# A change to a kernel

A Trainium2 kernel in Tile. Each change is traced through the code before it is run; then its result is given, and at the end why.

## The inputs

From the reference program:

~~~python
D_MODEL = 2048
BATCH = 1
SEQ = 256
DEPTH = 2
N_MIXERS = 2
N_RWKV_LAYERS = (DEPTH + 1) // 2
N_DIFF_LAYERS = DEPTH // 2
NORM_EPS = 1e-6
RWKV_HEAD = 64
RWKV_HEADS = D_MODEL // RWKV_HEAD
RWKV_WIDTH = RWKV_HEADS * RWKV_HEAD
DECAY_LORA = 96
ICLR_LORA = 96
GN_EPS = 64e-5
N_SHIFT_PATHS = 6
DIFF_HEAD = 64
DIFF_HEADS = D_MODEL // (2 * DIFF_HEAD)
DIFF_WIDTH = DIFF_HEADS * 2 * DIFF_HEAD
SUBLN_EPS = 1e-5
Q_BLOCK = 128
kernel_name = "rwkv7_diffattn_interleaved_trunk"
_drawn_inputs = setup_inputs
def setup_inputs(seed: int = 0) -> dict:
    key = jax.random.key(seed)
    ks = jax.random.split(key, 24)
    nr, nd = N_RWKV_LAYERS, N_DIFF_LAYERS
    D = D_MODEL
    n = jax.random.normal
    return {
        "x": n(ks[0], (BATCH, SEQ, D), jnp.float32),
        "norm_w": 1.0 + 0.02 * n(ks[1], (DEPTH, D), jnp.float32),
        "rwkv_mu": jax.random.uniform(ks[2], (nr, N_SHIFT_PATHS, D), jnp.float32),
        "rwkv_w_in": n(ks[3], (nr, D, 4 * RWKV_WIDTH), jnp.float32) * D ** -0.5,
        "rwkv_w0": n(ks[4], (nr, D), jnp.float32) - 1.0,
        "rwkv_w1": n(ks[5], (nr, D, DECAY_LORA), jnp.float32) * D ** -0.5,
        "rwkv_w2": n(ks[6], (nr, DECAY_LORA, D), jnp.float32) * (0.1 * DECAY_LORA ** -0.5),
        "rwkv_a0": 0.1 * n(ks[7], (nr, D), jnp.float32),
        "rwkv_a1": n(ks[8], (nr, D, ICLR_LORA), jnp.float32) * D ** -0.5,
        "rwkv_a2": n(ks[9], (nr, ICLR_LORA, D), jnp.float32) * (0.1 * ICLR_LORA ** -0.5),
        "rwkv_k_k": 0.85 + 0.05 * n(ks[10], (nr, D), jnp.float32),
        "rwkv_k_a": 1.0 + 0.05 * n(ks[11], (nr, D), jnp.float32),
        "rwkv_r_k": 0.1 * n(ks[12], (nr, RWKV_HEADS, RWKV_HEAD), jnp.float32),
        "rwkv_ln_w": 1.0 + 0.02 * n(ks[13], (nr, D), jnp.float32),
        "rwkv_ln_b": 0.01 * n(ks[14], (nr, D), jnp.float32),
        "rwkv_w_out": n(ks[15], (nr, RWKV_WIDTH, D), jnp.float32) * RWKV_WIDTH ** -0.5,
        "diff_w_in": n(ks[16], (nd, D, 4 * DIFF_WIDTH), jnp.float32) * D ** -0.5,
        "diff_lambda": 0.1 * n(ks[17], (nd, 4, DIFF_HEAD), jnp.float32),
        "diff_subln_w": 1.0 + 0.02 * n(ks[18], (nd, 2 * DIFF_HEAD), jnp.float32),
        "diff_w_out": n(ks[19], (nd, DIFF_WIDTH, D), jnp.float32) * DIFF_WIDTH ** -0.5,
        "final_norm_w": 1.0 + 0.02 * n(ks[20], (D,), jnp.float32),
    }
def setup_inputs(seed=0):
    import zlib
    import numpy as np
    out = dict(_drawn_inputs(seed))
    spreads = {}
    factors = {'rwkv_w1': 8.0,
     'rwkv_w2': 8.0,
     'rwkv_k_k': 7.46,
     'rwkv_ln_w': 5.66,
     'rwkv_ln_b': 8.0,
     'diff_lambda': 4.499,
     'diff_subln_w': 8.0,
     'final_norm_w': 2.882}
    for name, (base, spread) in spreads.items():
        noise = np.random.default_rng([zlib.crc32(name.encode()), seed]).standard_normal(out[name].shape)
        drawn = base * np.exp(spread * noise) if base else spread * noise
        out[name] = __import__('jax').numpy.asarray(drawn.astype(out[name].dtype))
    for name, factor in factors.items():
        out[name] = (out[name] * factor).astype(out[name].dtype)
    return out
~~~

## The kernel

This version passes the check below. Parts that the changes do not touch are left out, as marked.

~~~python
import math
from contextlib import ExitStack
import concourse.bass as bass
import concourse.tile as tile
from concourse import mybir
from concourse.masks import make_identity
from concourse._compat import with_exitstack
F32 = mybir.dt.float32
F32R = mybir.dt.float32r
AF = mybir.ActivationFunctionType
ALU = mybir.AluOpType
AX = mybir.AxisListType
P = 128
D = 2048
T = 256
NT = T // P
KT = D // P
C = 64
NCH = T // C
NG = 4
NPG = 4
LORA = 96
DECAY_HALF = 0.5 * math.exp(-0.5)
NORM_EPS = 1e-6
GN_EPS = 64e-5
SUBLN_EPS = 1e-5
LAMBDA_INIT = 0.8 - 0.6 * math.exp(-0.3 * 1)
N_DIFF_HEADS = 16
MASKED = 1e30
@with_exitstack
def rwkv_diff_trunk(ctx, tc, x, norm_w, mu, w_in, w0, w1, w2, a0, a1, a2, k_k, k_a, r_k, ln_w, ln_b,
                    w_out, d_w_in, d_lam, d_subw, d_w_out, fin_w, out):
    nc = tc.nc
    base = ctx.enter_context(tc.tile_pool(name="base", bufs=1))
    stage = ExitStack()
    pools = {"cur": stage.enter_context(tc.tile_pool(name="start", bufs=1))}
    psp = ctx.enter_context(tc.tile_pool(name="psp", bufs=1, space=bass.MemoryType.PSUM))
    dr = ctx.enter_context(tc.tile_pool(name="dr", bufs=1, space=bass.MemoryType.DRAM))
    uid = [0]
    def S(shape, tag, bufs=1, dt=F32):
        uid[0] += 1
        return base.tile(shape, dt, name=f"{tag}_{uid[0]}", tag=tag, bufs=bufs)
    def L(shape, tag, bufs=1, dt=F32):
        uid[0] += 1
        return pools["cur"].tile(shape, dt, name=f"{tag}_{uid[0]}", tag=tag, bufs=bufs)
    def next_stage(name):
        stage.close()
        pools["cur"] = stage.enter_context(tc.tile_pool(name=name, bufs=1))
    def G():
        uid[0] += 1
        return psp.tile([P, 512], F32, name=f"gm_{uid[0]}", tag="gm", bufs=3)
    def I():
        uid[0] += 1
        return psp.tile([P, 512], F32, name=f"in_{uid[0]}", tag="in", bufs=5)
    V, A, PE, DMA = nc.vector, nc.scalar, nc.tensor, nc.sync
    mm = PE.matmul
# ... lines 57 to 82 left out
    ind = S([P, 2], "ind")
    nc.gpsimd.memset(ind, 0.0)
    nc.gpsimd.memset(ind[0:64, 0:1], 1.0)
    nc.gpsimd.memset(ind[64:128, 1:2], 1.0)
    mask = S([P, 2, C], "mask")
    nc.gpsimd.memset(mask, 1.0)
# ... lines 89 to 95 left out
    for h in range(2):
# ... lines 97 to 100 left out
        m = mtri[64 * h:64 * h + 32, h, :]
        V.tensor_scalar(m, m, -1.0, None, op0=ALU.add)
    zid = S([P, 16, 32], "zid")
    zid1 = L([P, 16, 32], "zid1")
# ... lines 105 to 116 left out
    odd = L([P, 1], "odd")
    V.tensor_reduce(odd, dup, axis=AX.X, op=ALU.add)
    V.tensor_tensor(zid1, zid1, zid, op=ALU.subtract)
    V.scalar_tensor_tensor(zid, zid1, odd, zid, op0=ALU.mult, op1=ALU.add)
    pps = I()
    PE.transpose(out=pps[:, 0:128], in_=prm, identity=ident)
# ... lines 123 to 125 left out
    omu = S([P, 96], "omu")
    V.tensor_scalar(omu, par[:, 32:128], -1.0, 1.0, op0=ALU.mult, op1=ALU.add)
    der = S([P, 16 * 5 + 1], "der")
    kkc = par[:, 128:144]
    rkc = par[:, 160:176]
    nkk, hkk, hka, oka, ha0 = (der[:, 16 * i:16 * i + 16] for i in range(5))
    subw = der[:, 80:81]
    V.tensor_scalar(nkk, kkc, -1.0, None, op0=ALU.mult)
    V.tensor_scalar(hkk, kkc, 0.5, None, op0=ALU.mult)
    V.tensor_scalar(hka, par[:, 144:160], 0.5, None, op0=ALU.mult)
    V.tensor_scalar(oka, par[:, 144:160], -0.5, 1.0, op0=ALU.mult, op1=ALU.add)
    V.tensor_scalar(ha0, par[:, 176:192], 0.5, None, op0=ALU.mult)
    V.tensor_scalar(subw, par[:, 192:193], 0.5 * (1.0 - LAMBDA_INIT), None, op0=ALU.mult)
    def rms_scale(ss, n, tag):
        r = S([P, ss.shape[1]], tag)
        A.activation(r, ss, AF.Sqrt, bias=eps[:, 0:1], scale=1.0 / n)
        V.reciprocal(r, r)
        return r
    def wtile(w, k0, c0):
        with tc.high_priority(offset=100000):
            raw = S([P, 2, 512], "wraw", 3)
            DMA.dma_start(raw, w[k0 * P:(k0 + 2) * P, c0:c0 + 512].rearrange("(k p) c -> p k c", p=P))
            hi = S([P, 2, 512], "whi", 3, F32R)
            A.copy(hi, raw)
            lo = S([P, 2, 512], "wlo", 3, F32R)
            V.tensor_tensor(lo, raw, hi.bitcast(F32), op=ALU.subtract)
        return hi, lo
    def gemm_tok(xs, w, k0, c0):
        ps = [G(), G()]
        n = len(xs)
        for kp in range(0, n, 2):
            hi, lo = wtile(w, k0 + kp, c0)
            for i in range(2):
                xk = xs[kp + i]
                for t in range(NT):
                    sl = slice(t * P, (t + 1) * P)
                    first, last = kp + i == 0, kp + i == n - 1
                    mm(ps[t], xk[:, 0, sl], hi[:, i, :], start=first, stop=False)
                    mm(ps[t], xk[:, 0, sl], lo[:, i, :], start=False, stop=False)
                    mm(ps[t], xk[:, 1, sl], hi[:, i, :], start=False, stop=last)
        return ps
    def gemm_ch(xs, w, k0, c0):
        ps = [G(), G()]
        n = len(xs)
        for kp in range(0, n, 2):
            hi, lo = wtile(w, k0 + kp, c0)
            for i in range(2):
                xk = xs[kp + i]
                for b in range(4):
                    o = ps[b // 2][:, (b % 2) * T:(b % 2 + 1) * T]
                    sl = slice(b * P, (b + 1) * P)
                    first = kp + i == 0 and b % 2 == 0
                    last = kp + i == n - 1 and b % 2 == 1
                    mm(o, hi[:, i, sl], xk[:, 0, :], start=first, stop=False)
                    mm(o, hi[:, i, sl], xk[:, 1, :], start=False, stop=False)
                    mm(o, lo[:, i, sl], xk[:, 0, :], start=False, stop=last)
        return ps
    ss0 = S([P, NT], "ss0")
    ht = S([P, KT, T + 1], "big")
    V.memset(ht[:, :, 0:1], 0.0)
    for t in range(NT):
        sq = L([P, D], "sq")
        A.activation(sq, xin[:, t, :], AF.Square, accum_out=ss0[:, t:t + 1])
    rs0 = rms_scale(ss0, D, "rs0")
    for t in range(NT):
        V.tensor_scalar(xin[:, t, :], xin[:, t, :], rs0[:, t:t + 1], None, op0=ALU.mult)
    for kp in range(0, KT, 2):
        ps = I()
        for i in range(2):
# ... lines 195 to 197 left out
        for i in range(2):
            if i == 0:
                A.activation(ht[:, kp + i, 1:T + 1], ps[:, i * T:(i + 1) * T], AF.Copy,
                             scale=par[:, kp + i:kp + i + 1])
            else:
                V.tensor_scalar(ht[:, kp + i, 1:T + 1], ps[:, i * T:(i + 1) * T], par[:, kp + i:kp + i + 1], None,
                                op0=ALU.mult)
    def mix(path, k):
        col = path * 16 + k
        m1 = S([P, T], "mx1", 2)
        A.activation(m1, ht[:, k, 1:T + 1], AF.Copy, scale=omu[:, col:col + 1])
        xs = S([P, T], "mx2", 2)
        V.scalar_tensor_tensor(xs, ht[:, k, 0:T], par[:, 32 + col:33 + col], m1, op0=ALU.mult, op1=ALU.add)
        return xs
    def split(src, scale, scale_ap=None, xk=None):
        if xk is None:
            xk = S([P, 2, T], "xs", 18, F32R)
        s = scale if scale_ap is None else scale_ap
        A.activation(xk[:, 0, :], src, AF.Copy, scale=s)
        V.scalar_tensor_tensor(xk[:, 1, :], src, s, xk[:, 0, :].bitcast(F32), op0=ALU.mult, op1=ALU.subtract)
        return xk
    def mix_split(path):
        tiles = []
        for k in range(KT):
            xs = mix(path, k)
            xk = S([P, 2, T], "xs", 18, F32R)
            A.copy(xk[:, 0, :], xs)
            V.tensor_tensor(xk[:, 1, :], xs, xk[:, 0, :].bitcast(F32), op=ALU.subtract)
            tiles.append(xk)
        return tiles
    tw = S([LORA + 1, T], "tw")
    ta = S([LORA, T], "ta")
    nc.gpsimd.memset(tw[LORA:LORA + 1, :], 1.0)
    for path, wl, dst in ((1, w1s, tw), (4, a1s, ta)):
        ps = I()
        for k in range(KT):
            xs = mix(path, k)
            mm(ps[0:LORA, 0:T], wl[:, k, :], xs, start=(k == 0), stop=(k == KT - 1))
        if path == 1:
            A.activation(dst[0:LORA, :], ps[0:LORA, 0:T], AF.Tanh)
        else:
            V.tensor_copy(dst, ps[0:LORA, 0:T])
    next_stage("rwkv")
    bdt = [L([P, NCH, P], f"bdt{i}") for i in range(1)]
    kdt = [L([P, NCH, P], f"kdt{i}") for i in range(1)]
    vd = [L([P, NPG, P], f"vd{i}") for i in range(2)]
    ud = L([P, NPG, P], "ud")
    sd = L([P, NPG, P], "sd")
    zf = L([P, NPG * NCH, C], "zf")
    for t_ in bdt + kdt + vd + [ud, sd, zf]:
        nc.gpsimd.memset(t_, 0.0)
    rd = dr.tile([KT, P, T], F32, name="rd")
    vdr = dr.tile([T, D], F32, name="vdr")
    xs_r = mix_split(0)
    for j in range(NG):
        ps = gemm_ch(xs_r, w_in[0], 0, 512 * j)
        for i in range(2):
            ev = L([P, 512], "y", 8)
            A.copy(ev, ps[i])
            DMA.dma_start(rd[4 * j + 2 * i:4 * j + 2 * i + 2].rearrange("b p t -> p b t"),
                          ev.rearrange("p (b t) -> p b t", b=2))
    xs_v = mix_split(3)
    for j in range(NG):
        ps = gemm_tok(xs_v, w_in[0], 0, 2 * D + 512 * j)
        for t in range(NT):
            ev = L([P, 512], "y", 8)
            A.copy(ev, ps[t])
            DMA.dma_start(vdr[t * P:(t + 1) * P, 512 * j:512 * j + 512], ev)
    xs_k = mix_split(2)
    kt_ = S([P, KT, T], "acc")
    ys = {}
    bon = {}
    def chunks(ap):
        return ap.rearrange("p (c t) -> p c t", c=NCH)
    def prep(j):
        w2s = L([LORA + 1, 512], "w2s")
        DMA.dma_start(w2s[0:LORA, :], w2[0, :, 512 * j:512 * j + 512])
        DMA.dma_start(w2s[LORA:LORA + 1, :], w0[0:1, 512 * j:512 * j + 512])
        a2s = L([LORA, 512], "a2s")
        DMA.dma_start(a2s, a2[0, :, 512 * j:512 * j + 512])
        th = L([P, NT, 512], "th")
        for t in range(NT):
            ps = I()
            mm(ps, tw[:, t * P:(t + 1) * P], w2s, start=True, stop=True)
            A.activation(th[:, t, :], ps, AF.Tanh, scale=0.5)
        V.tensor_scalar(th, th, 1.0, None, op0=ALU.add)
        nb = I()
        nbv = nb[:, 0:32].rearrange("p (e t q h) -> p e t q h", e=2, t=NT, q=NPG)
        for q in range(NPG):
            b = 4 * j + q
            sq = L([P, T], "sq", 2)
            A.activation(sq, kt_[:, b, :], AF.Square, scale=kkc[:, b:b + 1])
            for t in range(NT):
                mm(nbv[:, 0, t, q, :], sq[:, t * P:(t + 1) * P], ind, start=True, stop=True)
        rn = L([P, NT, NPG, 2], "rn", 2)
        V.tensor_scalar(rn, nbv[:, 0], 1e-24, None, op0=ALU.max)
        V.reciprocal(rn, rn)
        rns = L([P, NPG, NCH], "rns", 2)
        for h in range(2):
            for e in range(2):
                V.tensor_copy(rns[64 * h:64 * h + 64].rearrange("p q (t e) -> p q t e", e=2)[:, :, :, e],
                              rn[64 * e:64 * e + 64, :, :, h].rearrange("p t q -> p q t"))
        dcy = L([P, NPG, NCH - 1], "dcy", 2)
        ws = L([P, NPG, NCH, C], "ws")
        art, gks, gbr, bks = [], [], [], []
        bps = I()
        bpv = bps[:, 0:16].rearrange("p (t q h) -> p t q h", t=NT, q=NPG)
        for q in range(NPG):
            b = 4 * j + q
            kb = kt_[:, b, :]
            rt = L([P, T], "rt", 1)
            DMA.dma_start(rt, rd[b])
            zps = I()
            mm(zps[:, 0:T], a2s[:, q * P:(q + 1) * P], ta, start=True, stop=True)
            ti = L([P, T], "ti", 1)
            A.activation(ti, zps[:, 0:T], AF.Tanh, bias=ha0[:, b:b + 1], scale=0.5)
            lps = I()
            for t in range(NT):
                mm(lps[:, 130 * t:130 * t + 130], th[:, t, q * P:(q + 1) * P], mtri.rearrange("p h j -> p (h j)"),
                   start=True, stop=True)
            pp = L([P, NCH, 65], "pp", 1)
            pi = L([P, NCH, 65], "pi", 1)
            A.activation(pp.rearrange("p c j -> p (c j)"), lps[:, 0:260], AF.Exp, scale=-DECAY_HALF)
            A.activation(pi.rearrange("p c j -> p (c j)"), lps[:, 0:260], AF.Exp, scale=DECAY_HALF)
            V.tensor_tensor(dcy[:, q, :], pp[:, 0:3, 64], pi[:, 1:4, 0], op=ALU.mult)
            e2 = L([P, T], "e2", 1)
            V.scalar_tensor_tensor(chunks(e2), chunks(ti), 1.0, pi[:, :, 1:65], op0=ALU.add, op1=ALU.mult)
            kf = L([P, T], "kf", 1)
            A.activation(kf, ti, AF.Identity, bias=oka[:, b:b + 1], scale=hka[:, b:b + 1])
            V.tensor_tensor(kf, kf, kb, op=ALU.mult)
            ar = L([P, NCH, 2, C], "art", 4)
            V.scalar_tensor_tensor(ar[:, :, 0, :], chunks(kb), nkk[:, b:b + 1], pp[:, :, 0:64], op0=ALU.mult,
                                   op1=ALU.mult)
            V.tensor_tensor(ar[:, :, 1, :], chunks(rt), pp[:, :, 1:65], op=ALU.mult)
            bd, kd = bdt[0], kdt[0]
            for h in range(2):
                s = slice(64 * h, 64 * h + 64)
                V.scalar_tensor_tensor(bd[s, :, s], chunks(kb)[s], hkk[s, b:b + 1], chunks(e2)[s], op0=ALU.mult,
                                       op1=ALU.mult)
                V.tensor_tensor(kd[s, :, s], chunks(kf)[s], pi[s, :, 1:65], op=ALU.mult)
            pr = L([P, T], "sq", 2)
            V.scalar_tensor_tensor(pr, rt, rkc[:, b:b + 1], kf, op0=ALU.mult, op1=ALU.mult)
            for t in range(NT):
                mm(bpv[:, t, q, :], pr[:, t * P:(t + 1) * P], ind, start=True, stop=True)
            gb = I()
            gk = I()
            for src, ps in ((bd, gb), (kd, gk)):
                for c in range(NCH):
                    mm(ps[:, c * P:(c + 1) * P], src[:, c, :], ar[:, c, :, :].rearrange("p a t -> p (a t)"),
                       start=True, stop=True)
            gkm = L([P, NCH, 2, C], "gkm", 4)
            V.tensor_tensor(gkm.rearrange("p c a t -> p c (a t)"), gk.rearrange("p (c t) -> p c t", c=NCH),
                            mask.rearrange("p a t -> p (a t)").unsqueeze(1).broadcast_to([P, NCH, P]), op=ALU.mult)
            gbm = L([P, NCH, C], "gbm", 4)
            gbv = gb.rearrange("p (c a t) -> p c a t", c=NCH, a=2)
            V.tensor_tensor(gbm, gbv[:, :, 1, :], mask[:, 1, :].unsqueeze(1).broadcast_to([P, NCH, C]), op=ALU.mult)
            V.tensor_tensor(ws[:, q], gbv[:, :, 0, :], rns[:, q, :].unsqueeze(2).broadcast_to([P, NCH, C]),
                            op=ALU.mult)
            bk = L([P, NCH, 2, C], "bks", 4)
            for e, src in ((0, bd), (1, kd)):
                tp = I()
                tpv = tp.rearrange("p (c n) -> p c n", c=NCH)
                for c in range(NCH):
                    PE.transpose(out=tpv[:, c, :], in_=src[:, c, :], identity=ident)
                A.copy(bk[0:64, :, e, :], tpv[0:64, :, 0:64])
                V.tensor_copy(bk[64:128, :, e, :], tpv[64:128, :, 64:128])
            art.append(ar)
            gks.append(gkm)
            gbr.append(gbm)
            bks.append(bk)
        bo = L([P, NT, NPG, 2], "bon", 3)
        V.tensor_copy(bo, bpv)
        bon[j] = bo
        return dict(art=art, gk=gks, gb=gbr, bk=bks, ws=ws, rns=rns, dcy=dcy)
    def inverse(j, g):
        ws = g["ws"].rearrange("p q c t -> p (q c) t")
        wp = L([P, 32, 32], "wp")
        for q in range(4):
            s = slice(32 * q, 32 * q + 32)
            o = 32 * (q % 2)
            V.transpose(out=wp[s], in_=ws[s, :, o:o + 32].rearrange("p c t -> p t c").unsqueeze(2)
                        .broadcast_to([32, 32, 2, 16]))
        zp = L([P, 16, 32], "zp")
        V.tensor_copy(zp, zid)
        for t in range(31, 0, -1):
            c0 = t // 2
            n = 16 - c0
            tmp = L([P, 136], "itmp", 1)
            tv = tmp[:, 0:n * t].rearrange("p (n i) -> p n i", n=n)
            V.tensor_tensor(tv, wp[:, t, 0:t].unsqueeze(1).broadcast_to([P, n, t]),
                            zp[:, c0:16, t:t + 1].broadcast_to([P, n, t]), op=ALU.mult)
            V.tensor_tensor(zp[:, c0:16, 0:t], zp[:, c0:16, 0:t], tv, op=ALU.add)
        for q in range(4):
            s = slice(32 * q, 32 * q + 32)
            o = 32 * (q % 2)
            V.transpose(out=zf[s, :, o:o + 32].rearrange("p c (k d) -> p k d c", d=2), in_=zp[s])
        zt = L([P, 16, 32], "zp")
        for q in (0, 2):
            s = slice(32 * q, 32 * q + 32)
            V.transpose(out=zt[s], in_=zf[s, :, 0:32])
        m1p = I()
        m1 = L([P, 16, 32], "wp")
        for pc in range(16):
            for h in range(2):
                s, d = slice(64 * h, 64 * h + 32), slice(64 * h + 32, 64 * h + 64)
                mm(m1p[d, pc * 32:pc * 32 + 32], ws[s, pc, 32:64], zt[s, pc, :], start=True, stop=True)
        A.copy(m1[32:64], m1p[32:64].rearrange("p (c t) -> p c t", c=16))
        V.tensor_copy(m1[96:128], m1p[96:128].rearrange("p (c t) -> p c t", c=16))
        zps = I()
        for pc in range(16):
            for h in range(2):
                s, d = slice(64 * h, 64 * h + 32), slice(64 * h + 32, 64 * h + 64)
                mm(zps[s, pc * 32:pc * 32 + 32], m1[d, pc, :], zf[d, pc, 32:64], start=True, stop=True)
        A.copy(zf[0:32, :, 32:64], zps[0:32].rearrange("p (c t) -> p c t", c=16))
        V.tensor_copy(zf[64:96, :, 32:64], zps[64:96].rearrange("p (c t) -> p c t", c=16))
    def scan(j, g):
        y = [L([P, 512], "y", 8) for _ in range(NT)]
        prev = None
        for c in range(NCH):
            vt, ut = vd[c % 2], ud
            vsrc = vdr[c * C:(c + 1) * C, 512 * j:512 * j + 512].rearrange("s (q h n) -> s q h n", q=NPG, h=2)
            for h in range(2):
                s = slice(64 * h, 64 * h + 64)
                DMA.dma_start(vt[s, :, s], vsrc[:, :, h, :])
            xy = I()
            xyv = xy.rearrange("p (q n) -> p q n", q=NPG)
            for q in range(NPG):
                mm(xyv[:, q, :], g["gk"][q][:, c].rearrange("p a t -> p (a t)"), vt[:, q, :], start=(q == 0),
                   stop=False)
            if c > 0:
                for q in range(NPG):
                    mm(xyv[:, q, :], g["art"][q][:, c].rearrange("p a t -> p (a t)"), sd[:, q, :], start=False,
                       stop=False)
            mm(xy[0:64, 0:2], zeros, zeros[:, 0:2], start=False, stop=True)
            xs = L([P, NPG, C], "xsc", 2)
            A.copy(xs[0:64], xyv[0:64, :, 0:64])
            V.tensor_copy(xs[64:128], xyv[0:64, :, 64:128])
            us = I()
            usv = us[:, 0:256].rearrange("p (q n) -> p q n", q=NPG)
            for q in range(NPG):
                for h in range(2):
                    s = slice(64 * h, 64 * h + 64)
                    mm(usv[s, q, :], zf[s, q * NCH + c, :], xs[s, q, :], start=True, stop=True)
            for h in range(2):
                s = slice(64 * h, 64 * h + 64)
                V.tensor_tensor(ut[s, :, s], usv[s], g["rns"][s, :, c:c + 1].broadcast_to([64, NPG, C]), op=ALU.mult)
            for q in range(NPG):
                mm(xyv[64:128, q, :], g["gb"][q][:, c, :], ut[:, q, :], start=False, stop=(q == NPG - 1))
            if c < NCH - 1:
                ds_ = I()
                dsv = ds_[:, 0:256].rearrange("p (q n) -> p q n", q=NPG)
                for e, op in ((1, vt), (0, ut)):
                    for q in range(NPG):
                        for h in range(2):
                            s = slice(64 * h, 64 * h + 64)
                            mm(dsv[s, q, :], g["bk"][q][s, c, e, :], op[s, q, s], start=(e == 1 and q == 0),
                               stop=(e == 0 and q == NPG - 1))
                st = L([P, NPG, C], "st", 2)
                dbc = g["dcy"][:, :, c:c + 1].broadcast_to([P, NPG, C])
                if prev is None:
                    V.tensor_tensor(st, dsv, dbc, op=ALU.mult)
                else:
                    V.tensor_tensor(st, dsv, prev, op=ALU.add)
                    V.tensor_tensor(st, st, dbc, op=ALU.mult)
                A.copy(sd[0:64, :, 0:64], st[0:64])
                V.tensor_copy(sd[64:128, :, 64:128], st[64:128])
                prev = st
            p0 = 64 * (c % 2)
            A.copy(y[c // 2][p0:p0 + 64, :], xy[64:128, :])
        ys[j] = y
    for j in range(NG):
        ps = gemm_ch(xs_k, w_in[0], 0, D + 512 * j)
        for i in range(2):
            A.copy(kt_[:, 4 * j + 2 * i:4 * j + 2 * i + 2, :].rearrange("p b t -> p (b t)"), ps[i])
        g = prep(j)
        inverse(j, g)
        scan(j, g)
    xs_g = mix_split(5)
    pw = S([P, 8, 512], "big")
    def bc_heads(ap, n=8):
        return ap.unsqueeze(2).broadcast_to([P, n, 512 // n])
    def post(j, gps):
        lnw, lnb, sq = pw[:, 0], pw[:, 1], pw[:, 2]
        DMA.dma_start(lnw, ln_w[0:1, 512 * j:512 * j + 512].broadcast_to([P, 512]))
        DMA.dma_start(lnb, ln_b[0:1, 512 * j:512 * j + 512].broadcast_to([P, 512]))
        outs = []
        for t in range(NT):
            gt = pw[:, 3 + t]
            A.activation(gt, gps[t], AF.Tanh, scale=0.5)
            V.scalar_tensor_tensor(gt, gt, 1.0, gps[t], op0=ALU.add, op1=ALU.mult)
            y = ys[j][t]
            yv = y.rearrange("p (h n) -> p h n", h=8)
            mn = L([P, 8], "mn", 2)
            V.tensor_reduce(mn, yv, axis=AX.X, op=ALU.add)
            V.tensor_scalar(mn, mn, -1.0 / 64, None, op0=ALU.mult)
            V.tensor_tensor(yv, yv, bc_heads(mn), op=ALU.add)
            A.activation(sq, y, AF.Square)
            vr = L([P, 8], "vr", 2)
            V.tensor_reduce(vr, sq.rearrange("p (h n) -> p h n", h=8), axis=AX.X, op=ALU.add)
            A.activation(vr, vr, AF.Sqrt, bias=eps[:, 1:2], scale=1.0 / 64)
            V.reciprocal(vr, vr)
            V.tensor_tensor(yv, yv, bc_heads(vr), op=ALU.mult)
            V.tensor_tensor(y, y, lnw, op=ALU.mult)
            vn = pw[:, 5 + t]
            DMA.dma_start(vn, vdr[t * P:(t + 1) * P, 512 * j:512 * j + 512])
            vnv = vn.rearrange("p (h n) -> p h n", h=8)
            V.tensor_tensor(vnv, vnv, bc_heads(bon[j][:, t].rearrange("p q h -> p (q h)")), op=ALU.mult)
            V.tensor_tensor(vn, vn, lnb, op=ALU.add)
            V.tensor_tensor(y, y, vn, op=ALU.add)
            V.tensor_tensor(y, y, gt, op=ALU.mult)
            outs.append(y)
        return outs
    def to_k(outs):
        tiles = []
        for kp in range(2):
            ps = I()
            for i in range(2):
                for t in range(NT):
                    PE.transpose(out=ps[:, i * T + t * P:i * T + (t + 1) * P],
                                 in_=outs[t][:, (2 * kp + i) * P:(2 * kp + i + 1) * P], identity=ident)
            for i in range(2):
                tiles.append(split(ps[:, i * T:(i + 1) * T], 0.5))
        return tiles
    for j in range(NG):
        gps = gemm_tok(xs_g, w_in[0], 0, 3 * D + 512 * j)
        ys[j] = post(j, gps)
    acc = S([P, NT, D], "acc")
    for t in range(NT):
        DMA.dma_start(acc[:, t, :], xr[:, t, :])
    ss1 = S([P, NT, 4], "ss1")
    xt = []
    for half in range(2):
        for cb in range(4):
            if cb == 0:
                yt = to_k(ys[2 * half]) + to_k(ys[2 * half + 1])
                if half == 1:
                    next_stage("diff")
            ps = gemm_tok(yt, w_out[0], 8 * half, 512 * cb)
            for t in range(NT):
                a = acc[:, t, 512 * cb:512 * cb + 512]
                V.tensor_tensor(a, ps[t], a, op=ALU.add)
                if half == 1:
                    sq = L([P, 512], "psq", 1)
                    A.activation(sq, a, AF.Square, accum_out=ss1[:, t, cb:cb + 1])
            if half == 1:
                for kp in range(2):
                    tp = I()
                    for i in range(2):
                        k = 4 * cb + 2 * kp + i
                        for t in range(NT):
                            PE.transpose(out=tp[:, i * T + t * P:i * T + (t + 1) * P],
                                         in_=acc[:, t, k * P:(k + 1) * P], identity=ident)
                    for i in range(2):
                        k = 4 * cb + 2 * kp + i
                        xt.append(split(tp[:, i * T:(i + 1) * T], None, par[:, 16 + k:17 + k],
                                        None if k < 8 else L([P, 2, T], "xt", 8, F32R)))
    def row_scale(ss, tag):
        tot = L([P, NT], tag + "t")
        V.tensor_reduce(tot, ss, axis=AX.X, op=ALU.add)
        return rms_scale(tot, D, tag)
    rs1 = row_scale(ss1, "rs1")
    rsh = L([P, NT], "rsh")
    V.tensor_scalar(rsh, rs1, 0.5, None, op0=ALU.mult)
    ones = L([P, P], "ones")
    nc.gpsimd.memset(ones, 1.0)
    rbp = I()
    for t in range(NT):
        dg = L([P, P], "dg", 2)
        V.tensor_scalar(dg, ident, rs1[:, t:t + 1], None, op0=ALU.mult)
        mm(rbp[:, t * P:(t + 1) * P], ones, dg, start=True, stop=True)
    rb = L([P, 2, T], "rb")
    V.tensor_scalar(rb[:, 0, :], rbp[:, 0:T], 0.125, None, op0=ALU.mult)
    V.tensor_copy(rb[:, 1, :], rbp[:, 0:T])
    dl = L([P, 4, 64], "dl")
    DMA.dma_start(dl.rearrange("p a b -> p (a b)"),
                  d_lam[0].rearrange("a b -> (a b)").unsqueeze(0).broadcast_to([P, 256]))
    lv = L([P, 2, 64], "lv")
    dlv = dl.rearrange("p (e a) b -> p e a b", a=2)
    V.tensor_tensor(lv, dlv[:, :, 0, :], dlv[:, :, 1, :], op=ALU.mult)
    ls = L([P, 2], "ls")
    V.tensor_reduce(ls, lv, axis=AX.X, op=ALU.add)
    A.activation(ls, ls, AF.Exp)
    nlam = L([P, 1], "nlam")
    V.tensor_tensor(nlam, ls[:, 1:2], ls[:, 0:1], op=ALU.subtract)
    V.tensor_scalar(nlam, nlam, -LAMBDA_INIT, None, op0=ALU.add)
    dist = L([P, 384], "dist")
    disti = L([P, 384], "disti", 1, mybir.dt.int32)
# ... lines 585 to 593 left out
    yth = [S([P, 8, 2, T], "big", 1, F32R), L([P, 8, 2, T], "yt2", 1, F32R)]
    for j in range(NG):
        qk = []
        for e in range(2):
            ps = gemm_ch(xt, d_w_in[0], 0, e * D + 512 * j)
            dst = L([P, 4, T], ("qt", "kt2")[e], 2)
            for i in range(2):
                V.tensor_tensor(dst[:, 2 * i:2 * i + 2, :], ps[i].rearrange("p (b t) -> p b t", b=2),
                                rb[:, e, :].unsqueeze(1).broadcast_to([P, 2, T]), op=ALU.mult)
            qk.append(dst)
        qt, kt2 = qk
        ps = gemm_tok(xt, d_w_in[0], 0, 2 * D + 512 * j)
        vv = []
        for t in range(NT):
            v_ = L([P, 512], "vv", 4)
            A.activation(v_, ps[t], AF.Copy, scale=rs1[:, t:t + 1])
            vv.append(v_)
        ps = gemm_tok(xt, d_w_in[0], 0, 3 * D + 512 * j)
        gg = []
        for t in range(NT):
            g_ = L([P, 512], "gt", 2)
            A.activation(g_, ps[t], AF.Tanh, scale=rsh[:, t:t + 1])
            V.scalar_tensor_tensor(g_, g_, 1.0, ps[t], op0=ALU.add, op1=ALU.mult)
            gg.append(g_)
        po = [I(), I()]
# ... lines 619 to 659 left out
        A.activation(ssq, ssq, AF.Sqrt, bias=eps[:, 2:3], scale=1.0 / 128)
        V.reciprocal(ssq, ssq)
        V.tensor_tensor(ssq, ssq, i0, op=ALU.mult)
        V.tensor_tensor(ssq, ssq, rs1.unsqueeze(2).broadcast_to([P, NT, 4]), op=ALU.mult)
# ... lines 664 to 704 left out
_INS = ['x', 'norm_w', 'rwkv_mu', 'rwkv_w_in', 'rwkv_w0', 'rwkv_w1', 'rwkv_w2', 'rwkv_a0', 'rwkv_a1', 'rwkv_a2',
        'rwkv_k_k', 'rwkv_k_a', 'rwkv_r_k', 'rwkv_ln_w', 'rwkv_ln_b', 'rwkv_w_out', 'diff_w_in', 'diff_lambda',
        'diff_subln_w', 'diff_w_out', 'final_norm_w']
_OUTS = [((1, 256, 2048), 'float32')]
def kernel(**inputs):
# ... lines 710 to 716 left out
    for name in _INS:
        a = _np.ascontiguousarray(inputs[name])
        arrays[f"in_{name}_dram"] = a
        args.append(nc.dram_tensor(f"in_{name}_dram", a.shape, _mybir.dt.from_np(a.dtype), kind="ExternalInput").ap())
    for i, (shape, dtype) in enumerate(_OUTS):
        dt = _mybir.dt.from_np(_np.dtype(dtype))
        args.append(nc.dram_tensor(f"out_{i}_dram", shape, dt, kind="ExternalOutput").ap())
# ... lines 724 to 729 left out
~~~

## The check

Each version is built for the chip and then run in the instruction-level simulator with its race detector on. The run must end, and the outputs must be finite and agree with the reference within bounds. A version can fail by a data race, a semaphore race, a deadlock, NaN or inf, wrong values, a read of memory that it has not written, or a refusal by the build. The simulator fills memory that was never written with NaN and refuses most reads of bytes that still belong to an earlier tile. Tile gives a tile its slot at its first write; tiles of one tag take their slots in the order in which the code first writes them, while other ready work may be reordered; a deadlock over slots is found when the kernel is built.

## Change 1, to the kernel above

~~~diff
--- before.py
+++ after.py
@@ -204,9 +204,9 @@
                                 op0=ALU.mult)
     def mix(path, k):
         col = path * 16 + k
-        m1 = S([P, T], "mx1", 2)
+        m1 = S([P, T], "mx1", 1)
         A.activation(m1, ht[:, k, 1:T + 1], AF.Copy, scale=omu[:, col:col + 1])
-        xs = S([P, T], "mx2", 2)
+        xs = S([P, T], "mx2", 1)
         V.scalar_tensor_tensor(xs, ht[:, k, 0:T], par[:, 32 + col:33 + col], m1, op0=ALU.mult, op1=ALU.add)
         return xs
     def split(src, scale, scale_ap=None, xk=None):
@@ -243,29 +243,20 @@
     vd = [L([P, NPG, P], f"vd{i}") for i in range(2)]
     ud = L([P, NPG, P], "ud")
     sd = L([P, NPG, P], "sd")
-    zf = L([P, NPG * NCH, C], "zf")
-    for t_ in bdt + kdt + vd + [ud, sd, zf]:
+    zfs = [L([P, NPG * NCH, C], f"zf{i}") for i in range(2)]
+    for t_ in bdt + kdt + vd + [ud, sd] + zfs:
         nc.gpsimd.memset(t_, 0.0)
     rd = dr.tile([KT, P, T], F32, name="rd")
+    kd_ = dr.tile([KT, P, T], F32, name="kd")
     vdr = dr.tile([T, D], F32, name="vdr")
-    xs_r = mix_split(0)
-    for j in range(NG):
-        ps = gemm_ch(xs_r, w_in[0], 0, 512 * j)
+    yd = dr.tile([T, D], F32, name="yd")
+    def path_ch(xs, j, c0, dst):
+        ps = gemm_ch(xs, w_in[0], 0, c0 + 512 * j)
         for i in range(2):
-            ev = L([P, 512], "y", 8)
+            ev = L([P, 512], "ev", 2)
             A.copy(ev, ps[i])
-            DMA.dma_start(rd[4 * j + 2 * i:4 * j + 2 * i + 2].rearrange("b p t -> p b t"),
+            DMA.dma_start(dst[4 * j + 2 * i:4 * j + 2 * i + 2].rearrange("b p t -> p b t"),
                           ev.rearrange("p (b t) -> p b t", b=2))
-    xs_v = mix_split(3)
-    for j in range(NG):
-        ps = gemm_tok(xs_v, w_in[0], 0, 2 * D + 512 * j)
-        for t in range(NT):
-            ev = L([P, 512], "y", 8)
-            A.copy(ev, ps[t])
-            DMA.dma_start(vdr[t * P:(t + 1) * P, 512 * j:512 * j + 512], ev)
-    xs_k = mix_split(2)
-    kt_ = S([P, KT, T], "acc")
-    ys = {}
     bon = {}
     def chunks(ap):
         return ap.rearrange("p (c t) -> p c t", c=NCH)
@@ -281,32 +272,35 @@
             mm(ps, tw[:, t * P:(t + 1) * P], w2s, start=True, stop=True)
             A.activation(th[:, t, :], ps, AF.Tanh, scale=0.5)
         V.tensor_scalar(th, th, 1.0, None, op0=ALU.add)
-        nb = I()
-        nbv = nb[:, 0:32].rearrange("p (e t q h) -> p e t q h", e=2, t=NT, q=NPG)
-        for q in range(NPG):
-            b = 4 * j + q
-            sq = L([P, T], "sq", 2)
-            A.activation(sq, kt_[:, b, :], AF.Square, scale=kkc[:, b:b + 1])
-            for t in range(NT):
-                mm(nbv[:, 0, t, q, :], sq[:, t * P:(t + 1) * P], ind, start=True, stop=True)
-        rn = L([P, NT, NPG, 2], "rn", 2)
-        V.tensor_scalar(rn, nbv[:, 0], 1e-24, None, op0=ALU.max)
-        V.reciprocal(rn, rn)
         rns = L([P, NPG, NCH], "rns", 2)
-        for h in range(2):
-            for e in range(2):
-                V.tensor_copy(rns[64 * h:64 * h + 64].rearrange("p q (t e) -> p q t e", e=2)[:, :, :, e],
-                              rn[64 * e:64 * e + 64, :, :, h].rearrange("p t q -> p q t"))
         dcy = L([P, NPG, NCH - 1], "dcy", 2)
         ws = L([P, NPG, NCH, C], "ws")
         art, gks, gbr, bks = [], [], [], []
+        if j % 2 == 0:
+            cont = S([P, NPG, 2, NCH, 2, C], "acc")
+        else:
+            cont = L([P, NPG, 2, NCH, 2, C], "cont")
         bps = I()
         bpv = bps[:, 0:16].rearrange("p (t q h) -> p t q h", t=NT, q=NPG)
         for q in range(NPG):
             b = 4 * j + q
-            kb = kt_[:, b, :]
+            kb = L([P, T], "kb", 2)
+            DMA.dma_start(kb, kd_[b])
             rt = L([P, T], "rt", 1)
             DMA.dma_start(rt, rd[b])
+            sq = L([P, T], "sq", 1)
+            A.activation(sq, kb, AF.Square, scale=kkc[:, b:b + 1])
+            nb = I()
+            nbv = nb[:, 0:4].rearrange("p (t h) -> p t h", t=NT)
+            for t in range(NT):
+                mm(nbv[:, t, :], sq[:, t * P:(t + 1) * P], ind, start=True, stop=True)
+            rn = L([P, NT, 2], "rn", 2)
+            V.tensor_scalar(rn, nbv, 1e-24, None, op0=ALU.max)
+            V.reciprocal(rn, rn)
+            for h in range(2):
+                for e in range(2):
+                    V.tensor_copy(rns[64 * h:64 * h + 64, q].rearrange("p (t e) -> p t e", e=2)[:, :, e],
+                                  rn[64 * e:64 * e + 64, :, h])
             zps = I()
             mm(zps[:, 0:T], a2s[:, q * P:(q + 1) * P], ta, start=True, stop=True)
             ti = L([P, T], "ti", 1)
@@ -325,7 +319,7 @@
             kf = L([P, T], "kf", 1)
             A.activation(kf, ti, AF.Identity, bias=oka[:, b:b + 1], scale=hka[:, b:b + 1])
             V.tensor_tensor(kf, kf, kb, op=ALU.mult)
-            ar = L([P, NCH, 2, C], "art", 4)
+            ar = cont[:, q, 0]
             V.scalar_tensor_tensor(ar[:, :, 0, :], chunks(kb), nkk[:, b:b + 1], pp[:, :, 0:64], op0=ALU.mult,
                                    op1=ALU.mult)
             V.tensor_tensor(ar[:, :, 1, :], chunks(rt), pp[:, :, 1:65], op=ALU.mult)
@@ -335,7 +329,7 @@
                 V.scalar_tensor_tensor(bd[s, :, s], chunks(kb)[s], hkk[s, b:b + 1], chunks(e2)[s], op0=ALU.mult,
                                        op1=ALU.mult)
                 V.tensor_tensor(kd[s, :, s], chunks(kf)[s], pi[s, :, 1:65], op=ALU.mult)
-            pr = L([P, T], "sq", 2)
+            pr = L([P, T], "sq", 1)
             V.scalar_tensor_tensor(pr, rt, rkc[:, b:b + 1], kf, op0=ALU.mult, op1=ALU.mult)
             for t in range(NT):
                 mm(bpv[:, t, q, :], pr[:, t * P:(t + 1) * P], ind, start=True, stop=True)
@@ -345,32 +339,33 @@
                 for c in range(NCH):
                     mm(ps[:, c * P:(c + 1) * P], src[:, c, :], ar[:, c, :, :].rearrange("p a t -> p (a t)"),
                        start=True, stop=True)
-            gkm = L([P, NCH, 2, C], "gkm", 4)
+            gkm = cont[:, q, 1]
             V.tensor_tensor(gkm.rearrange("p c a t -> p c (a t)"), gk.rearrange("p (c t) -> p c t", c=NCH),
                             mask.rearrange("p a t -> p (a t)").unsqueeze(1).broadcast_to([P, NCH, P]), op=ALU.mult)
-            gbm = L([P, NCH, C], "gbm", 4)
+            gbm = L([P, NCH, C], "gbm", 8)
             gbv = gb.rearrange("p (c a t) -> p c a t", c=NCH, a=2)
             V.tensor_tensor(gbm, gbv[:, :, 1, :], mask[:, 1, :].unsqueeze(1).broadcast_to([P, NCH, C]), op=ALU.mult)
             V.tensor_tensor(ws[:, q], gbv[:, :, 0, :], rns[:, q, :].unsqueeze(2).broadcast_to([P, NCH, C]),
                             op=ALU.mult)
-            bk = L([P, NCH, 2, C], "bks", 4)
+            bk = L([P, NCH, 2, C], "bks", 6)
             for e, src in ((0, bd), (1, kd)):
                 tp = I()
                 tpv = tp.rearrange("p (c n) -> p c n", c=NCH)
                 for c in range(NCH):
                     PE.transpose(out=tpv[:, c, :], in_=src[:, c, :], identity=ident)
                 A.copy(bk[0:64, :, e, :], tpv[0:64, :, 0:64])
-                V.tensor_copy(bk[64:128, :, e, :], tpv[64:128, :, 64:128])
+                A.copy(bk[64:128, :, e, :], tpv[64:128, :, 64:128])
             art.append(ar)
             gks.append(gkm)
             gbr.append(gbm)
             bks.append(bk)
-        bo = L([P, NT, NPG, 2], "bon", 3)
+        bo = L([P, NT, NPG, 2], "bon", 4)
         V.tensor_copy(bo, bpv)
         bon[j] = bo
         return dict(art=art, gk=gks, gb=gbr, bk=bks, ws=ws, rns=rns, dcy=dcy)
     def inverse(j, g):
         ws = g["ws"].rearrange("p q c t -> p (q c) t")
+        zf = zfs[j % 2]
         wp = L([P, 32, 32], "wp")
         for q in range(4):
             s = slice(32 * q, 32 * q + 32)
@@ -402,16 +397,16 @@
                 s, d = slice(64 * h, 64 * h + 32), slice(64 * h + 32, 64 * h + 64)
                 mm(m1p[d, pc * 32:pc * 32 + 32], ws[s, pc, 32:64], zt[s, pc, :], start=True, stop=True)
         A.copy(m1[32:64], m1p[32:64].rearrange("p (c t) -> p c t", c=16))
-        V.tensor_copy(m1[96:128], m1p[96:128].rearrange("p (c t) -> p c t", c=16))
+        A.copy(m1[96:128], m1p[96:128].rearrange("p (c t) -> p c t", c=16))
         zps = I()
         for pc in range(16):
             for h in range(2):
                 s, d = slice(64 * h, 64 * h + 32), slice(64 * h + 32, 64 * h + 64)
                 mm(zps[s, pc * 32:pc * 32 + 32], m1[d, pc, :], zf[d, pc, 32:64], start=True, stop=True)
         A.copy(zf[0:32, :, 32:64], zps[0:32].rearrange("p (c t) -> p c t", c=16))
-        V.tensor_copy(zf[64:96, :, 32:64], zps[64:96].rearrange("p (c t) -> p c t", c=16))
+        A.copy(zf[64:96, :, 32:64], zps[64:96].rearrange("p (c t) -> p c t", c=16))
     def scan(j, g):
-        y = [L([P, 512], "y", 8) for _ in range(NT)]
+        zf = zfs[j % 2]
         prev = None
         for c in range(NCH):
             vt, ut = vd[c % 2], ud
@@ -431,7 +426,7 @@
             mm(xy[0:64, 0:2], zeros, zeros[:, 0:2], start=False, stop=True)
             xs = L([P, NPG, C], "xsc", 2)
             A.copy(xs[0:64], xyv[0:64, :, 0:64])
-            V.tensor_copy(xs[64:128], xyv[0:64, :, 64:128])
+            A.copy(xs[64:128], xyv[0:64, :, 64:128])
             us = I()
             usv = us[:, 0:256].rearrange("p (q n) -> p q n", q=NPG)
             for q in range(NPG):
@@ -462,18 +457,35 @@
                 A.copy(sd[0:64, :, 0:64], st[0:64])
                 V.tensor_copy(sd[64:128, :, 64:128], st[64:128])
                 prev = st
-            p0 = 64 * (c % 2)
-            A.copy(y[c // 2][p0:p0 + 64, :], xy[64:128, :])
-        ys[j] = y
+            ye = L([P, 512], "ev", 2)
+            A.copy(ye[64:128], xy[64:128, :])
+            DMA.dma_start(yd[c * C:(c + 1) * C, 512 * j:512 * j + 512], ye[64:128])
+    xs_k = mix_split(2)
     for j in range(NG):
-        ps = gemm_ch(xs_k, w_in[0], 0, D + 512 * j)
-        for i in range(2):
-            A.copy(kt_[:, 4 * j + 2 * i:4 * j + 2 * i + 2, :].rearrange("p b t -> p (b t)"), ps[i])
-        g = prep(j)
-        inverse(j, g)
-        scan(j, g)
+        path_ch(xs_k, j, D, kd_)
+    xs_r = mix_split(0)
+    gs = {}
+    def analyse(j):
+        gs[j] = prep(j)
+        inverse(j, gs[j])
+    for j in range(NG):
+        path_ch(xs_r, j, 0, rd)
+        if j < 2:
+            analyse(j)
+    xs_v = mix_split(3)
+    for j in range(NG):
+        ps = gemm_tok(xs_v, w_in[0], 0, 2 * D + 512 * j)
+        for t in range(NT):
+            ev = L([P, 512], "ev", 2)
+            A.copy(ev, ps[t])
+            DMA.dma_start(vdr[t * P:(t + 1) * P, 512 * j:512 * j + 512], ev)
+        scan(j, gs[j])
+        if j < 2:
+            analyse(j + 2)
     xs_g = mix_split(5)
     pw = S([P, 8, 512], "big")
+    yfin = L([P, NG, NT, 512], "cont")
+    ys = {}
     def bc_heads(ap, n=8):
         return ap.unsqueeze(2).broadcast_to([P, n, 512 // n])
     def post(j, gps):
@@ -485,21 +497,24 @@
             gt = pw[:, 3 + t]
             A.activation(gt, gps[t], AF.Tanh, scale=0.5)
             V.scalar_tensor_tensor(gt, gt, 1.0, gps[t], op0=ALU.add, op1=ALU.mult)
-            y = ys[j][t]
-            yv = y.rearrange("p (h n) -> p h n", h=8)
+            y = yfin[:, j, t]
+            DMA.dma_start(y, yd[t * P:(t + 1) * P, 512 * j:512 * j + 512])
+            vn = pw[:, 5 + t]
+            DMA.dma_start(vn, vdr[t * P:(t + 1) * P, 512 * j:512 * j + 512])
             mn = L([P, 8], "mn", 2)
-            V.tensor_reduce(mn, yv, axis=AX.X, op=ALU.add)
+            V.tensor_reduce(mn, y.rearrange("p (h n) -> p h n", h=8), axis=AX.X, op=ALU.add)
             V.tensor_scalar(mn, mn, -1.0 / 64, None, op0=ALU.mult)
-            V.tensor_tensor(yv, yv, bc_heads(mn), op=ALU.add)
-            A.activation(sq, y, AF.Square)
             vr = L([P, 8], "vr", 2)
-            V.tensor_reduce(vr, sq.rearrange("p (h n) -> p h n", h=8), axis=AX.X, op=ALU.add)
+            for h in range(8):
+                A.activation(sq[:, 64 * h:64 * h + 64], y[:, 64 * h:64 * h + 64], AF.Square, bias=mn[:, h:h + 1],
+                             accum_out=vr[:, h:h + 1])
             A.activation(vr, vr, AF.Sqrt, bias=eps[:, 1:2], scale=1.0 / 64)
             V.reciprocal(vr, vr)
-            V.tensor_tensor(yv, yv, bc_heads(vr), op=ALU.mult)
+            V.tensor_tensor(mn, mn, vr, op=ALU.mult)
+            for h in range(8):
+                A.activation(y[:, 64 * h:64 * h + 64], y[:, 64 * h:64 * h + 64], AF.Identity, bias=mn[:, h:h + 1],
+                             scale=vr[:, h:h + 1])
             V.tensor_tensor(y, y, lnw, op=ALU.mult)
-            vn = pw[:, 5 + t]
-            DMA.dma_start(vn, vdr[t * P:(t + 1) * P, 512 * j:512 * j + 512])
             vnv = vn.rearrange("p (h n) -> p h n", h=8)
             V.tensor_tensor(vnv, vnv, bc_heads(bon[j][:, t].rearrange("p q h -> p (q h)")), op=ALU.mult)
             V.tensor_tensor(vn, vn, lnb, op=ALU.add)
~~~

### Trace

**Step 1. The hunks in order.**
- `mix`: tags `mx1` and `mx2` go from 2 slots to 1.
- Set-up: `zf` becomes two tiles `zfs`. DRAM tiles `kd_` and `yd` are added. The r and k projections go through `path_ch` and tag `ev` (2 slots). `kt_` and tag `y` (8 slots) leave.
- `prep`: the norm moves inside the q loop, with its own `nb = I()`. `kb` is loaded from `kd_`. `ar` and `gkm` become views of `cont` (tag `acc` for even j, tag `cont` for odd j).
- `prep`: `sq` has 1 slot, `gbm` 8, `bks` 6, `bon` 4. One V copy becomes an A copy.
- `inverse` and `scan`: `zf = zfs[j % 2]`, and some copies move to A. Chunk results leave through `ye` to `yd`.
- Driver: `analyse(0)` and `analyse(1)` now run before `scan(0)`. After that, `analyse(j + 2)` follows `scan(j)`.
- `post`: `y` is a view of `yfin` (tag `cont`) and is loaded from `yd`. Centring and scaling are done by per-head activations.

**Step 2. `mx1` and `mx2` with one slot.** Trip k writes `m1`, then `xs`. Trip k+1 writes `m1` once the V instruction of trip k has read it, and `xs` once the split or matmul has read it. No reader of trip k needs a tile of trip k+1, so this only serialises.

**Step 3. Space.** Bytes per partition that leave: `mx1`/`mx2` 2048, `y` 16384, `art` 8192, `gkm` 8192, `sq` 1024, in all 35840. Bytes that arrive: second `zf` 4096, `ev` 4096, `cont` 16384, `kb` 2048, four more `gbm` 4096, two more `bks` 4096, in all 34816. `bon` and `rn` change by under 100 bytes. `acc` stays at 4096 floats, since `[4,2,4,2,64]` has that many. The stage does not grow.

**Step 4. DRAM writers.** `kd_[b]` is read in `prep`. All four `path_ch(xs_k, j, D, kd_)` calls are written earlier. `rd[b]` for group j needs blocks 4j to 4j+3, and `path_ch(xs_r, j, 0, rd)` precedes `analyse(j)` for j = 0 and 1. Groups 2 and 3 are analysed after the whole r loop. `vdr` columns of group j are written just before `scan(j, gs[j])`. `yd` rows c·64 to c·64+63 are filled by the four chunks before `post`. Every read has a writer, and Tile's dependencies order it.

**Step 5. The norm per q.** `nbv` has 4 columns and each matmul is a closed group with `start=True, stop=True`. The second clears only the bits of the first, and nothing accumulates onto it. The `rns` copy for h, e writes times t·2+e from `rn[64e:64e+64, :, h]`, the old mapping restricted to one q. All 4 columns of each half are written. The values hold.

**Step 6. Tags that now carry two groups.** Groups 0 and 1 are both alive before `scan(0)`. For `gbm`, 2·4 = 8 against 8 slots. `rns` and `dcy`: 2 against 2. `zfs`: one each. `cont`: one in `acc`, one in `cont`. `ws` has one slot, but `inverse(0)` reads it last, before `prep(1)` writes it. These fit. For `bks`, 2·4 = 8 tiles against `bk = L([P, NCH, 2, C], "bks", 6)`.

**Step 7. Is the shortage of `bks` closed by reordering?** Group 0 takes slots 0 to 3, and q = 0 and 1 of group 1 take slots 4 and 5. The tile for q = 2 needs slot 0, held by `g["bk"][0]` of group 0. Its readers are the `mm(dsv[s, q, :], g["bk"][q][s, c, e, :], ...)` lines of `scan(0)`, at c = 0, 1 and 2. `scan(0)` is written later, but its ready work may be moved ahead, since the V projection uses `G()` banks and does not depend on `bks`. The shortage alone does not yet prove a cycle, so another tag that `scan(0)` needs, `in`, has to be counted.

**Step 8. The five `in` banks.** For q = 2 of group 1, `tp = I()` with e = 0 is filled by the transposes, and its evacuation `A.copy(bk[0:64, :, e, :], ...)` is the first write of the blocked `bk`. That bank stays held. The e = 1 bank is evacuated into the same `bk`, so it is held as well. With `bps` this makes 3 of 5.

For q = 3, `nb`, `zps`, `lps`, `gb` and `gk` pass through the 2 remaining banks. Their readers write `rn`, `ti`, `pp`, `pi`, `gkm`, `gbm` and `ws`, none of them blocked; `bdt[0]` and `kdt[0]` are free because the q = 2 transposes have read them. Then the two `tp` banks of q = 3 fill, with their evacuations behind the next `bks` tile. Held now: 4 `tp` banks and `bps`. The copy to `bo` frees `bps`, which leaves one bank.

**Step 9. Through `inverse(1)` to `scan(0)`.** `inverse(1)` needs `m1p`, then `zps`, one at a time, so one bank suffices. In `scan(0)`, c = 0, `xy = I()` takes the last bank. It cannot be released early, because `mm(xyv[64:128, q, :], g["gb"][q][:, c, :], ut[:, q, :], ...)` writes it after `ut`, and `ut` comes from `usv`. `us = I()` needs a second bank, and all four others hold `tp` tiles.

The circle is: `us` waits for a `tp` bank, that `tp` waits for its copy into `bk`, the copy waits for a `bks` slot, and the slot waits for `scan(0)` reads at c = 0 to 2, which need `ut` from `us`. Could `scan(0)` take its banks before those `tp` tiles? Tiles of one tag are first written in code order, and the four `tp` tiles precede `xy` and `us`. No schedule escapes.

**Step 10. The remaining places.** `ye[64:128]` is written and read on the same half. In `post`, the Square with `bias=mn` and `accum_out=vr` gives the centred sum of squares. Identity with scale `vr` and bias `mn*vr` equals (y+mn)·vr. `yfin` takes the `cont` slot after `scan(3)`. The copies moved to A read PSUM, which the Trainium skill's PSUM page allows ScalarE. No further fault shows.

**Step 11. Forecast.** The sole fault found is the slot cycle between `bks` (6 slots for 8 live tiles) and the five `in` banks. It is fixed by code order and so certain, and it should appear when the kernel is built, before any value is computed. The expected outcome is a deadlock.

Verdict before the run: it deadlocks (chance of passing: 4 in 100).

### Result

The version deadlocked.

~~~text
DeadlockException: Deadlock detected!
Tile big_1221_6156 (needed by I-6304, InstDMACopy from kernel.py::493) is waiting for a slot of tag 'big' of pool 'base' (bufs=1); all of that tag's slots are held by big_21_142.
Tile w2s_949_4868 (needed by I-4869, InstDMACopy from kernel.py::265) is waiting for a slot of tag 'w2s' of pool 'rwkv' (bufs=1); all of that tag's slots are held by w2s_775_4037.
Tile bks_561_2817 (needed by I-2823, InstTensorCopy from kernel.py::356) is waiting for a slot of tag 'bks' of pool 'rwkv' (bufs=6); all of that tag's slots are held by bks_371_1939, bks_390_2011, bks_409_2083, bks_428_2155, bks_523_2673, bks_542_2745.
Tile a2s_950_4871 (needed by I-4872, InstDMACopy from kernel.py::268) is waiting for a slot of tag 'a2s' of pool 'rwkv' (bufs=1); all of that tag's slots are held by a2s_776_4040.
Tile rt_805_4129 (needed by I-4130, InstDMACopy from kernel.py::290) is waiting for a slot of tag 'rt' of pool 'rwkv' (bufs=1); all of that tag's slots are held by rt_786_4057.
Tile kb_823_4199 (needed by I-4200, InstDMACopy from kernel.py::288) is waiting for a slot of tag 'kb' of pool 'rwkv' (bufs=2); all of that tag's slots are held by kb_785_4055, kb_804_4127.
Tile xs_1181_6062 (needed by I-6063, InstTensorCopy from kernel.py::224) is waiting for a slot of tag 'xs' of pool 'base' (bufs=18); all of that tag's slots are held by xs_1175_6048, xs_1178_6055, xs_679_3584, xs_682_3591, xs_685_3598, xs_688_3605, xs_691_3612, xs_694_3619, xs_697_3626, xs_700_3633, xs_703_3640, xs_706_3647, xs_709_3654, xs_712_3661, xs_715_3668, xs_718_3675, xs_721_3682, xs_724_3689.
Tile mx1_1185_6072 (needed by I-6073, InstActivation from kernel.py::208) is waiting for a slot of tag 'mx1' of pool 'base' (bufs=1); all of that tag's slots are held by mx1_1182_6065.
Tile mx2_1183_6067 (needed by I-6068, InstTensorScalarPtr from kernel.py::210) is waiting for a slot of tag 'mx2' of pool 'base' (bufs=1); all of that tag's slots are held by mx2_1180_6060.
[cut]
~~~

## Trying a fix

Steps 6 to 9 found it: `bks_561_2817` is group 1's q = 2 tile, and the six holders are group 0's four (371 to 428) and group 1's first two (523, 542). Eight slots would hold all eight live tiles; one `wraw` slot pays the 4096 bytes of the two more. The message is cut.

~~~diff
--- before.py
+++ after.py
@@ -144,5 +144,5 @@
     def wtile(w, k0, c0):
         with tc.high_priority(offset=100000):
-            raw = S([P, 2, 512], "wraw", 3)
+            raw = S([P, 2, 512], "wraw", 2)
             DMA.dma_start(raw, w[k0 * P:(k0 + 2) * P, c0:c0 + 512].rearrange("(k p) c -> p k c", p=P))
             hi = S([P, 2, 512], "whi", 3, F32R)
@@ -348,5 +348,5 @@
             V.tensor_tensor(ws[:, q], gbv[:, :, 0, :], rns[:, q, :].unsqueeze(2).broadcast_to([P, NCH, C]),
                             op=ALU.mult)
-            bk = L([P, NCH, 2, C], "bks", 6)
+            bk = L([P, NCH, 2, C], "bks", 8)
             for e, src in ((0, bd), (1, kd)):
                 tp = I()
~~~

Groups 0 and 1 fill eight slots, and group 2 asks only after `scan(0)` has read its four. No other tag is short in code order. Two more `bks` tiles cost 4096 bytes per partition and the dropped `wraw` slot returns 4096, so step 3's total stays below the passing kernel's. Each `raw` is dead after `lo`, so two slots only serialise. The values of the restructured norm and `post` remain untested, a smaller risk. Chance of passing: 88 in 100.

The patched version passed the check.

The run confirms that eight `bks` slots, with `wraw` at two, remove the deadlock, and that the values hold in the simulator; the patched version was not run on a chip. The patch cures the fault for the check and keeps every part of the change. It gives up one staging buffer for weight loads. Whether the patch fits without the `wraw` hunk is not proven.

## Why change 1 failed

The deciding rule comes from the check's text: tiles of one tag are first written in code order. The `tp` tiles of group 1 therefore come before the `xy` and `us` of `scan(0)`, and other ready work may move ahead only as far as slots and banks allow.

Before the change, each group was prepared, inverted and scanned before the next, so four `bks` slots held the four live tiles.

That the bank count closes the circle is likely: no `in` tile is printed.

On a chip. The build stops while the instructions are being ordered, so no program exists and nothing reaches a chip.

The trace in hindsight. Steps 6 to 9 found the cause, and step 6 decided it. The run of the patched version bears out the slot count.

Step 3 is false in "The stage does not grow". `mx1` and `mx2` belong to `base`, so in the stage 33792 bytes leave and 34816 arrive, about 1 KiB more. Only the total over both pools falls, by about 1024.

The message confirms that q = 2 of group 1 is the first blocked `bks` tile. It does not confirm the bank count of steps 8 and 9, since no `in` entry is printed.

To carry over. When a change prepares a second group before the first is consumed, count the live tiles of each tag against its slots. For a tag that falls short, follow the PSUM tiles whose evacuation writes it, and count the banks left for the consumer that would free a slot.
